# A change to a kernel

A Trainium2 kernel in raw Bass. Each change is traced through the code before it is run; then its result is given, and at the end why.

## The inputs

From the reference program:

~~~python
D_MODEL = 1024
BATCH = 1
SEQ = 256
DEPTH = 1
GRID_W = 64
CTX_LEN = 256
M_HEADS = 8
M_QK_DIM = 64
M_V_DIM = 128
M_QK = M_HEADS * M_QK_DIM
M_V = M_HEADS * M_V_DIM
M_CHUNK = 64
H_HEADS = 8
H_K_DIM = 128
H_V_DIM = 128
H_K = H_HEADS * H_K_DIM
H_V = H_HEADS * H_V_DIM
H_CHUNK = 16
FFN_HIDDEN = 2816
N_MOD = 9
EPS = 1e-6
PROJ_SIZES = (M_QK, M_QK, M_V, M_V, 2 * M_HEADS, 2 * M_HEADS,
              H_K, 2 * H_K, H_V, H_V, D_MODEL, D_MODEL)
DEPTH_2 = 2
D_FF = 2816
NSA_HEADS = 8
NSA_GROUPS = 2
NSA_HPG = NSA_HEADS // NSA_GROUPS
NSA_DH = 64
CMP_BLOCK = 32
CMP_STRIDE = 16
CMP_HIDDEN = 256
SEL_BLOCK = 64
SEL_TOPN = 16
WINDOW = 512
Q_BLOCK = 64
GLA_HEADS = 4
GLA_DK = 128
GLA_DV = 256
GLA_RANK = 16
GLA_TAU = 16.0
GLA_CHUNK = 64
REL_BUCKETS = 32
REL_MAX_DIST = 1024
NEG = -1e30
D_IN = sum(W_IN_SPLITS)
_drawn_inputs = setup_inputs
def setup_inputs(seed=0):
    out = dict(first_inputs(seed))
    for name, value in second_inputs(seed + 1).items():
        if name != "x":
            out[name + "_2"] = value
    return out
def setup_inputs(seed=0):
    import zlib
    import numpy as np
    out = dict(_drawn_inputs(seed))
    spreads = {}
    factors = {'mlstm_norm': 4.247,
     'hgrn_lb_logits': 5.844,
     'hgrn_norm': 2.743,
     'cmp_pos_k_2': 4.309,
     'gla_a_b_2': 2.905,
     'ffn2_norm': 3.015}
    for name, (base, spread) in spreads.items():
        noise = np.random.default_rng([zlib.crc32(name.encode()), seed]).standard_normal(out[name].shape)
        drawn = base * np.exp(spread * noise) if base else spread * noise
        out[name] = jnp.asarray(drawn.astype(out[name].dtype))
    for name, factor in factors.items():
        out[name] = (out[name] * factor).astype(out[name].dtype)
    return out
~~~

## The kernel

This version passes the check below. Parts that the changes do not touch are left out, as marked.

~~~python
import math
import numpy as np
import concourse.bass as bass
from concourse import mybir
from contextlib import ExitStack
F32 = mybir.dt.float32
F32R = mybir.dt.float32r
I32 = mybir.dt.int32
ALU = mybir.AluOpType
ACT = mybir.ActivationFunctionType
AX = mybir.AxisListType
P = 128
D = 1024
KD = D // P
S = 256
ST = S // P
F = 2816
FT = F // P
N = 512
CW = 4
FIRST = 16512
SLOTS = 4
# ... lines 23 to 28 left out
def build(nc, t, out):
    ctx = ExitStack()
    with ctx:
# ... lines 32 to 39 left out
        AT_XT = FIRST + 4 * SLOTS * CW * N
        AT_ARENA = AT_XT + 4 * KD * 2 * S
        def parts(name, at, *shape):
            return nc.alloc_sbuf_tensor_at(name, [P, *shape], F32R, offset=at)
# ... lines 44 to 70 left out
        gT = room(0, FT, 2 * S)
# ... lines 72 to 76 left out
        sum_c = [room(FT * 2 * S, 2, N), room(25600, 2, N)]
        xTl = room(13312, KD, 2 * S)
        xTl_r = parts("xT_low_parts", AT_ARENA + 4 * 13312, KD, 2 * S)
        high = parts("ring_high", AT_ARENA + 4 * 17408, SLOTS, CW * N)
# ... lines 81 to 86 stand in the diff
        cross = room(3072, 2, 2, S)
        both = room(4096, 2, 2, S)
# ... lines 89 to 99 left out
        Hm = room(10240, ST, D)
# ... lines 101 to 106 left out
        hTm_high, hTm_low = (parts(name, AT_ARENA + 4 * at, KD, S) for name, at in (("hTm_high", 17408), ("hTm_low", 19456)))
        hTx_high, hTx_low = (parts(name, AT_ARENA + 4 * at, KD, S) for name, at in (("hTx_high", 10240), ("hTx_low", 13312)))
        yTm_high, yTm_low = (parts(name, AT_ARENA + 4 * at, KD, S) for name, at in (("yTm_high", 6144), ("yTm_low", 8192)))
        part = room(4096, 4, N)
# ... lines 111 to 117 left out
        qh = room(12288, 4, S)
        QP = [room(10240 + 1024 * d, 4, S) for d in range(2)]
        KX = [room(13312 + 2048 * d, 2, 4, S) for d in range(2)]
# ... lines 121 to 130 left out
        rows = xn[:, :, :].rearrange("p a b -> p (a b)")
# ... lines 132 to 201 left out
        r2 = room(7168, ST, D)
        hT_high, hT_low = (parts(name, AT_ARENA + 4 * at, KD, S) for name, at in (("hT_high", 20080), ("hT_low", 22128)))
# ... lines 204 to 222 left out
        pair = [ctx.enter_context(nc.psum_tensor(f"pair{i}", [P, 2, N], F32)) for i in range(4)]
        bank = [pair[i // 2][:, i % 2, :] for i in range(8)]
        acc, trb, misc = bank[0:4], bank[4:6], bank[6:8]
        side = bank[2:4]
# ... lines 227 to 232 left out
        read = [sem(f"chunk_read{i}") for i in range(SLOTS)]
# ... lines 234 to 244 left out
        prod4_done = sem("wide_hidden")
        gh4_done = sem("wide_hidden_high")
# ... lines 247 to 253 left out
        evac = [sem(f"evacuated{i}") for i in range(4)]
        tr_full = sem("transposed")
        tr_out = sem("transposed_out")
# ... lines 257 to 289 left out
        hm_half = sem("matrix_memory_normed")
# ... lines 291 to 319 left out
        side_out = [sem(f"side_products_out{i}") for i in range(2)]
# ... lines 321 to 330 left out
        gm1_sig = sem("second_merge_gate_sigmoid")
# ... lines 332 to 354 left out
        dg_full = sem("diagonal_products")
        kx_done = sem("recurrence_keys")
# ... lines 357 to 366 left out
        class Count:
            def __init__(self):
                self.block = 0
                self.f = self.fstep = self.dn = self.full = self.turn = 0
                self.chunk = self.acc = self.tr = self.bc = self.resid = self.squares = self.sd = self.rstd = self.turned = self.split = self.seq = 0
                self.hn = self.y = self.d = self.e = self.g = self.a = self.p = 0
                self.raw = self.scaled = 0
# ... lines 374 to 380 stand in the diff
                return m
            return FIRST_MIX + layer * (MIX - len(PLAIN)) + sum(i not in PLAIN for i in range(m))
# ... lines 383 to 438 left out
        def _(pe):
            c = Count()
            owed = []
            def mm(o, l, r, start, stop, inc=None):
                m = pe.matmul(o, l, r, start=start, stop=stop)
                if inc is not None:
                    m.then_inc(inc, 1)
                elif owed:
                    m.then_inc(owed.pop(), 1)
            def chunk_wait(n, i=None, per=0):
                pe.wait_ge(loaded[n % SLOTS], up(16 * (n // SLOTS + 1), i, 16 * per))
# ... lines 450 to 554 left out
            def ffn(nt, raw=None, raw_next=False, double=False, bias=False):
# ... lines 556 to 598 left out
                def up_steps(j, f, steps):
                    for half, ks in steps:
                        if f == 0 and half == 0 and raw is None:
                            pe.wait_ge(x_split, c.split - (KD - max(ks.stop, 2) if nt == 4 else 2 - ks.start // 2))
                        o = pair[f % 2][:, half, :]
                        for k in ks:
                            wl, wh = weights(j, 2 * k + half, P)
                            last = half == 1 and k == KD - 1
# ... lines 607 to 618 left out
                def down_tile(j, i):
# ... lines 620 to 626 left out
                    pe.wait_ge(gl4_done if nt == 4 else g_done, c.f + fs[last_chunk] + 1)
# ... lines 628 to 634 stand in the diff
                            pe.wait_ge(prod4_done, c.f + FT)
                        wl, wh = weights(j, 2 * (f % 2) + n, N)
# ... lines 637 to 661 left out
            def down(nt, kt, src):
                for n in range(2):
                    for k in range(kt):
                        q = n * kt + k
                        ch = c.chunk + q // CW
                        if q % CW == 0:
                            chunk_wait(ch)
# ... lines 669 to 712 left out
            def flips(src, u, ready=None, value=None):
                if ready is not None:
                    pe.wait_ge(ready, value)
                for t_ in range(2):
                    if c.tr >= 4:
                        pe.wait_ge(tr_out, c.tr - 3)
                    for j in range(4):
                        m = pe.transpose(turn[c.tr % 4][:, j * P:(j + 1) * P],
                                         src[:, t_, (4 * u + j) * P:(4 * u + j + 1) * P], ident[:, :])
                    m.then_inc(tr_full, 1)
                    c.tr += 1
            def mlstm():
# ... lines 725 to 756 left out
                def values(h):
                    if h >= 1:
                        pe.wait_ge(h_done, h)
                    for d in range(2):
                        pe.wait_ge(pm_done, 2 * h + d + 1)
                        for tt in range(2):
                            keys = [n for n in range(4) if n >= 2 or (n <= tt if d == 0 else n >= tt)]
                            for n in keys:
                                m = pe.matmul(misc[d][:, tt * 129:(tt + 1) * 129],
# ... lines 766 to 788 stand in the diff
                    for i in range(4):
                        g, t_ = divmod(i, 2)
                        n, ts_ = c.acc + i, slice(t_ * P, (t_ + 1) * P)
                        if (part_, i) in between:
                            between[part_, i]()
                        if part_ == 0:
                            bank_wait(n)
                        if i == 0:
                            pe.wait_ge(tr_out, turned - 2 + 2 * part_)
                        for k in range(CW):
                            wl, wh = mix_weights(CW * (2 * part_ + g) + k, slice(0, N), t_ == 0)
                            k_, last = CW * part_ + k, part_ == 1 and k == CW - 1
                            whole = src[0][part_] if type(src[0]) is list else src[0]
                            mm3(acc[n % 4], whole[:, k_, ts_], src[1][:, k_, ts_], wl, wh, k_ == 0, last,
                                acc_full if last else None)
                        if t_:
                            owed.append(read[(c.chunk + 2 * part_ + g) % SLOTS])
                        if raw_next and part_ and i:
                            turn_raw("quad", i - 1, c.acc)
                c.acc += 4
                c.chunk += 4
                c.mix += 4
# ... lines 811 to 840 left out
            def level(hg, l, d):
# ... lines 842 to 845 left out
                if B < 64:
                    if 7 * hg + l:
                        pe.wait_ge(lv_p[d], 7 * hg + l)
                    for i in range(8):
                        st, hh = divmod(i, 4)
                        for half in range(2):
                            ks = slice(st * P + 64 * half, st * P + 64 * half + 64)
                            mm(b[64 * half:64 * half + 64, 64 * i:64 * i + 64], K[:, hh, ks], Q[:, hh, ks],
                               True, True, lv_a[d] if i == 7 and half else None)
                elif B == 64:
                    if hg:
                        pe.wait_ge(half_out, hg)
                    for i in range(8):
                        st, hh = divmod(i, 4)
# ... lines 860 to 862 left out
                else:
                    pe.wait_ge(lv_p[d], 7 * hg + 6)
                    for hh in range(4):
# ... lines 866 to 881 stand in the diff
                    pe.wait_ge(lv_g[d], 9 * hg + 9)
                for hh in range(4):
                    bank_wait(c.acc)
                    for st in range(2):
                        for d in range(2):
                            m = pe.matmul(acc[c.acc % 4][:, st * S:(st + 1) * S],
                                          KX[d][:, 1, hh, st * P:(st + 1) * P], QP[d][:, hh, :],
                                          start=d == 0, stop=d == 1)
                    m.then_inc(acc_full, 1)
# ... lines 891 to 903 stand in the diff
                            mm(acc[c.acc % 4][:, hh * P:(hh + 1) * P], src, vi[:, n, hh * P:(hh + 1) * P],
                               n == 0, n == 3, acc_full if n == 3 and hh == 3 else None)
                    c.acc += 1
            def hgrn():
                pe.wait_ge(permuted, 1)
                def beside(hg, l):
# ... lines 910 to 939 left out
            def bias_toeplitz():
                pe.wait_ge(bias_dma, 32)
                pe.matmul(bank[7][0:H, 0:RW], table, onehot, start=True, stop=True).then_inc(bias_rows, 1)
            def side_wait():
# ... lines 944 to 951 stand in the diff
                return ring_r[:, slot].rearrange("p a b -> p (a b)")[:, at], mix_high(len(mix_chunk) - 2, m)[:, at]
            def group_done():
                owed.append(read[(c.chunk + 1) % SLOTS])
                c.chunk += 2
                c.mix += 2
            def pre_bank():
                if c.pre >= 8:
                    pe.wait_ge(pre_out[c.pre % 8], c.pre // 8)
                c.pre += 1
                return bank[pre_of(c.pre - 1)]
            def pre_settled(banks):
                for n in range(c.pre - 8, c.pre):
# ... lines 964 to 970 stand in the diff
                for part in range(2):
                    if turned is not None:
# ... lines 973 to 979 stand in the diff
                               pre_full if k == KD - 1 else None)
                        if first and part == 0 and b is fs[0][0]:
                            first()
                    for b, ts_ in ts:
                        for k in range(CW * part, CW * part + CW):
                            wl, wh = mix_weights(k, slice(0, width), True)
                            mm3(b[:, 0:width], whole[:, k, ts_], rest[:, k, ts_], wl, wh, k == 0, k == KD - 1,
                                pre_full if k == KD - 1 else None)
                    if part == 0:
                        owed.append(read[c.chunk % SLOTS])
# ... lines 990 to 1001 stand in the diff
                        ts_ = slice(t_ * P, (t_ + 1) * P)
                        for k in range(CW * part, CW * part + CW):
                            wl, wh = mix_weights(k, slice(0, N), n == 0)
                            inc = None
                            if k == KD - 1:
                                inc = side_full
                            elif last and n and k == CW - 1:
                                inc = read[c.chunk % SLOTS]
                            mm3(b, src[0][:, k, ts_], src[1][:, k, ts_], wl, wh, k == 0, k == KD - 1, inc)
# ... lines 1011 to 1028 stand in the diff
                for ht in range(2):
                    mm(b[:, 32 * ht:32 * ht + 32], cmp_part[:, x, ht * P:(ht + 1) * P], sel, True, True,
# ... lines 1031 to 1110 left out
                def values(j):
                    if c.ns + j:
                        pe.wait_ge(ns_h, c.ns + j)
                    pe.wait_ge(ns_pa, 2 * (c.ns + j) + 2)
                    pe.wait_ge(ns_pb, 2 * (c.ns + j) + 2)
                    b = out_bank
                    for kind in range(2):
                        for g, f in enumerate(halves):
                            pe.matmul(b[f, 0:S], vsw[:, 0, kind * P + 64 * g:kind * P + 64 * g + 64],
                                      PT[:, g, kind * 384:kind * 384 + S], start=kind == 0, stop=False)
                    for g, f in enumerate(halves):
                        pe.matmul(b[f, 0:S], vcmp[:, g, :], PT[0:15, g, 768:1024], start=False, stop=False)
                    for kind in range(2):
                        for g, f in enumerate(halves):
                            m = pe.matmul(b[f, P:S], vsw[:, 1, kind * P + 64 * g:kind * P + 64 * g + 64],
                                          PT[:, g, kind * 384 + S:kind * 384 + 384], start=False, stop=kind == 1)
                    m.then_inc(ns_o, 1)
# ... lines 1128 to 1150 left out
            def layer():
                ffn(2, raw=("down", c.resid - 4), raw_next=True, double=not c.layer)
                mix_chunk.append(c.chunk)
                c.mix = 0
                c.split += 4
                c.layer += 1
# ... lines 1157 to 1169 stand in the diff
                pre_group((0,), (0, 1), 16, 280, 280)
                m = c.pre - 3
# ... lines 1172 to 1179 left out
                for n in range(4):
# ... lines 1181 to 1186 left out
                    for k in range(CW):
                        wl, wh = mix_weights(CW * g + k, slice(0, N), t_ == 0)
                        mm3(b, oaT_high[:, k, ts_], oaT_low(k)[:, ts_], wl, wh, k == 0, k == CW - 1,
                            side_full if k == CW - 1 else None)
                    c.side += 1
                    if t_:
# ... lines 1193 to 1200 stand in the diff
                    for n in (c.side - 2, c.side - 1):
                        pe.wait_ge(side_out[n % 2], n // 2 + 1)
                assert c.acc % 4 == 0
# ... lines 1204 to 1217 left out
        def _(act):
# ... lines 1219 to 1337 left out
            def split(b, j):
                ch = block_chunk[b] + j
                act.wait_ge(loaded[ch % SLOTS], 16 * (ch // SLOTS + 1))
                act.activation(high[:, ch % SLOTS, :],
                               ring[:, ch % SLOTS].rearrange("p a b -> p (a b)"), ACT.Copy).then_inc(high_ready, 1)
            def mix_split(l, m):
                ch = mix_chunk[l + 1] + m
                act.wait_ge(loaded[ch % SLOTS], 16 * (ch // SLOTS + 1))
                if l < 0 and m >= 3:
                    if m in (24, 25):
                        act.wait_ge(permuted, 1)
                    before = mix_chunk[0] + (m - 3 if m < 24 else 19 if m < 26 else m - 2 if m < 46 else max(43, m - 4))
                    act.wait_ge(read[before % SLOTS], before // SLOTS + 1)
                for half in (slice(0, 2 * N), slice(2 * N, 4 * N)):
                    act.activation(mix_high(l, m)[:, half], ring[:, ch % SLOTS].rearrange("p a b -> p (a b)")[:, half],
                                   ACT.Copy).then_inc(mix_high_ready, 1)
            def flips_high(dst, u, grid=False):
                for t_ in range(2):
                    act.wait_ge(tr_full, c.tr + 1)
                    o, src = turned_pair(dst, u, t_, turn[c.tr % 4], grid)
                    act.activation(o, src, ACT.Copy).then_inc(tr_high, 1)
                    c.tr += 1
            def ffn(nt, then_ffn=False, then_mix=None, raw=False, double=False):
                def root_take():
                    c.raw += 1
                    act.wait_ge(root_full, c.raw)
# ... lines 1364 to 1372 stand in the diff
                        act.wait_ge(prod4_done, f - 1)
                    act.activation(sil4[:, f % 2, :], pair[f % 2][:, 0, :], ACT.Silu).then_inc(sil4_done, 1)
                def cross_copy(f):
# ... lines 1376 to 1378 left out
                    act.activation(cross[:, f % 2, :, :], pair[f % 2][:, :, S:2 * S], ACT.Copy).then_inc(cross_done, 1)
                def gate(f):
# ... lines 1381 to 1387 left out
                    act.activation(sil2[:, f % 2, :], both[:, f % 2, 0, :], ACT.Silu).then_inc(sil_done, 1)
# ... lines 1389 to 1431 left out
            def mlstm():
# ... lines 1433 to 1443 left out
                for j in range(4):
                    act.wait_ge(pre_full, c.pre + 1)
                    act.activation(km[:, j, :], bank[pre_of(c.pre)][:, :], ACT.Identity,
                                   bias=bF[:, 4 + j:5 + j]).then_inc(pre_out[c.pre % 8], 1)
# ... lines 1448 to 1475 left out
                def sides(last):
                    for n in (last - 1, last):
                        act.wait_ge(side_out[n % 2], n // 2 + 1)
                for s in range(H):
# ... lines 1480 to 1486 left out
                    if s == 5:
# ... lines 1488 to 1497 stand in the diff
                act.activation(ssq[:, :], ssq[:, :], ACT.Sqrt).then_inc(hn_sd, 1)
                mix_split(-1, 21)
                flips_high(hTm_high, 0)
                act.activation(grid_low[:, :, S:2 * S], xTl_r[:, :, S:2 * S], ACT.Copy).then_inc(ctx_kept, 1)
# ... lines 1502 to 1515 left out
            def hgrn():
# ... lines 1517 to 1534 left out
                def query(hg, j):
                    act.wait_ge(acc_full, c.acc + 1)
                    act.activation(qh[:, j, :], acc[c.acc % 4][:, 0:S], ACT.Silu,
                                   bias=bF[:, 8 + 4 * hg + j:9 + 4 * hg + j]).then_inc(evac[c.acc % 4], 1)
# ... lines 1539 to 1653 left out
            def attention():
# ... lines 1655 to 1661 left out
                def turned(j, g):
# ... lines 1663 to 1666 left out
                    act.activation(PT[0:15, g, 768:896], head_banks[g][0][0:15, 384:N], ACT.Copy).then_inc(ns_pa, 1)
                def output(j):
                    act.wait_ge(ns_o, c.ns + j + 1)
                    act.activation(oaT_high[:, j, :], out_bank[:, 0:S], ACT.Copy).then_inc(oa_high, 1)
# ... lines 1671 to 1683 left out
                def values(n):
                    g, t_ = divmod(n, 2)
                    side_take((vb[:, t_, g * N:(g + 1) * N], lambda b: b[:, :], ACT.Identity, rstd[:, t_:t_ + 1]))
                def sigmoid_rest(v, done):
                    for n in (c.side - 2, c.side - 1):
                        act.wait_ge(side_out[n % 2], n // 2 + 1)
# ... lines 1690 to 1698 left out
                def merge_gate_(n, dst, done):
                    g, t_ = divmod(n, 2)
                    side_take((dst[:, t_, g * N:(g + 1) * N], lambda b: b[:, :], ACT.Exp, minus_root[:, t_:t_ + 1]))
                    if n == 3:
                        sigmoid_rest(dst, done)
                def beside(s):
# ... lines 1705 to 1724 stand in the diff
                        decays()
                    if s in (6, 7):
                        c.side += 2 if s == 6 else 1
# ... lines 1728 to 1736 left out
            def layer(l):
# ... lines 1738 to 1745 left out
                act.dma_start(gainC, t["ggain"][l:l + 1].to_broadcast([P, D])).then_inc(layer_in, 16)
# ... lines 1747 to 1762 stand in the diff
                for t_ in range(2):
# ... lines 1764 to 1767 left out
                act.activation(spare[:, :], ident[:, 0:1], ACT.Copy).then_inc(ga_exp, 1)
# ... lines 1769 to 1822 left out
        def _(dve):
# ... lines 1824 to 2000 left out
            def mix_low(l, m, halves=(0, 1)):
                slot = (mix_chunk[l + 1] + m) % SLOTS
                for n in halves:
                    half = slice(2 * n * N, 2 * (n + 1) * N)
                    dve.wait_ge(mix_high_ready, 2 * split_before(l, m) + n + 1)
                    w = ring[:, slot].rearrange("p a b -> p (a b)")[:, half]
                    dve.tensor_tensor(out=ring_r[:, slot].rearrange("p a b -> p (a b)")[:, half], in0=w,
                                      in1=mix_high(l, m)[:, half], op=ALU.subtract).then_inc(mix_low_ready, 1)
            def flips_low(high_, low_, u, grid=False):
                for t_ in range(2):
# ... lines 2011 to 2014 left out
                    dve.tensor_tensor(out=o, in0=src, in1=h, op=ALU.subtract).then_inc(tr_out, 1)
                    c.tr += 1
            def ffn(nt, update, then_ffn=False, then_mix=None, raw=False, double=False, bias=False, double_next=False):
# ... lines 2018 to 2028 left out
                def product_wide(f):
                    dve.wait_ge(sil4_done, f + 1)
                    dve.tensor_tensor(out=gT[:, f, :], in0=sil4[:, f % 2, :], in1=pair[f % 2][:, 1, :],
# ... lines 2032 to 2038 stand in the diff
                    dve.tensor_tensor(out=both[:, f % 2, :, :], in0=pair[f % 2][:, :, 0:S], in1=cross[:, f % 2, :, :],
# ... lines 2040 to 2278 left out
            def hgrn():
# ... lines 2280 to 2342 left out
                for hg in range(2):
# ... lines 2344 to 2350 left out
                    for d in range(2):
                        mix_low(-1, 28 + 8 * hg + 2 * d)
                        for j in range(4):
                            h = 4 * hg + j
# ... lines 2355 to 2361 stand in the diff
                        step(ins)
                        dve.tensor_tensor(out=QP[d], in0=qh, in1=FX[d][:, 0], op=ALU.mult).then_inc(lv_g[d], 1)
# ... lines 2364 to 2370 left out
                    for l in range(LEVELS):
                        for d in range(2):
                            update(hg, l, d)
                            if l < 6:
# ... lines 2375 to 2381 stand in the diff
                            mix_low(-1, LOWS[hg][l])
# ... lines 2383 to 2396 left out
                for tt in range(2):
                    b = acc[c.acc % 4]
                    ins = normed(1, tt, lambda hh, cols: b[:, hh * P:(hh + 1) * P])
                    ins.then_inc(evac[c.acc % 4], 1)
                    dve.wait_ge(evac[c.acc % 4], c.acc // 4 + 1)
                    c.acc += 1
                dve.memset(spare[:, :], 0.0).then_inc(hx_half, 1)
            def merge_second():
# ... lines 2405 to 2409 left out
                for g in range(2):
                    for t_ in range(2):
# ... lines 2412 to 2416 left out
                        dve.wait_ge(evac[n % 4], n // 4 + 1)
# ... lines 2418 to 2453 left out
            def compress_part(x):
                pre_give(lambda b: dve.tensor_copy(cmp_part[:, x, :], b[:, 0:S]))
# ... lines 2456 to 2459 left out
            def attention(l):
                def maxima(j, g):
                    h = PAIRS * g + j
                    if g == 0:
                        dve.wait_ge(ns_s, c.ns + j + 1)
                    if c.ns + j:
                        dve.wait_ge(ns_t, 2 * (c.ns + j - 1) + g + 1)
                    L = Lb[:, g, :]
                    for i, (lo, hi) in enumerate(SEGMENTS):
                        tt = i % 2
                        if i < 4:
                            src = head_banks[g][i // 2][:, (P if tt else 0):(P + S if tt else P)]
                            b = TB[:, h, 0 if tt else P:S]
                        else:
                            src = head_banks[g][0][:, 384 + 16 * tt:384 + 16 * tt + hi - lo]
                            b = TB[:, h, (31 if tt else 159):S:16]
                        ins = dve.tensor_tensor_reduce(L[:, lo:hi], src, b, 1.0, MASK_FLOOR, ALU.add, ALU.max,
                                                       mx[:, g, i:i + 1])
                    step(ins)
                    dve.tensor_scalar(mx[:, g, :], mx[:, g, :], -1.0, None, ALU.mult).then_inc(ns_m, 1)
# ... lines 2480 to 2525 left out
                def collect_far():
# ... lines 2527 to 2535 left out
                    dve.wait_ge(side_out[(c.side - 1) % 2], (c.side - 1) // 2 + 1)
                    dve.wait_ge(side_out[c.side % 2], c.side // 2)
# ... lines 2538 to 2571 left out
                def output_low(j):
                    dve.wait_ge(oa_high, c.ns + j + 1)
# ... lines 2574 to 2583 stand in the diff
                        scale(j, g)
                    beside(2 * j)
# ... lines 2586 to 2590 left out
            def layer(l):
# ... lines 2592 to 2598 stand in the diff
                dve.wait_ge(mix_root_out, c.layer)
                def rooted_take(dst, rows=P, scale=1.0):
                    pre_give(lambda b: dve.scalar_tensor_tensor(out=dst, in0=b[0:rows, 0:S], scalar=scale,
                                                                in1=rootM[0:rows, :], op0=ALU.mult, op1=ALU.mult))
                for x in range(2):
                    def blocks(b):
                        step(dve.tensor_tensor(out=kk_rooted[:, x, :], in0=b[:, 0:S], in1=rootM, op=ALU.mult))
                        for g in range(2):
                            for half in range(2):
                                f = slice(64 * half, 64 * half + 64)
                                src = kk_rooted[64 * g:64 * g + 64, x, 16 * half:16 * half + 240]
                                ins = dve.tensor_tensor(out=KK[f, x, :, 15 * g:15 * g + 15],
                                                        in0=src.rearrange("p (c l) -> p l c", l=16),
                                                        in1=pos[f, x, :].unsqueeze(2).to_broadcast([64, 16, 15]),
# ... lines 2613 to 2632 stand in the diff
                mix_low(l, 13)
                pre_give(lambda b: dve.tensor_copy(kcT[:, 0:15], b[:, 0:15]))
                c.pre += 1
# ... lines 2636 to 2673 left out
                step(normed(0))
# ... lines 2675 to 2683 stand in the diff
                for n in (c.side - 2, c.side - 1):
                    dve.wait_ge(side_out[n % 2], n // 2 + 1)
                def merged(n):
                    g, t_ = divmod(n, 2)
                    part = merge[:, n, :]
                    cols = slice(g * N, (g + 1) * N)
                    dve.wait_ge(gm1_sig, l + 1)
                    side_give(lambda b: dve.tensor_tensor(out=part, in0=b[:, :], in1=r2[:, t_, cols], op=ALU.mult))
                    m = c.side - 1
                    dve.wait_ge(side_out[m % 2], m // 2 + 1)
# ... lines 2694 to 2817 left out
def groups_of(w, col_lists):
    k = w.shape[0] // P
    for cols in col_lists:
        g = np.zeros((P, k, N), np.float32)
        g[:, :, :len(cols)] = w[:, cols].reshape(k, P, len(cols)).transpose(1, 0, 2)
        yield g
def kernel(**inputs):
# ... lines 2825 to 2828 left out
    tiles = []
    def add(w, col_lists):
        for g in groups_of(w, col_lists):
            tiles.extend(g[:, k] for k in range(g.shape[1]))
# ... lines 2833 to 2835 left out
        for part in range(2):
# ... lines 2837 to 2851 left out
        for of, i in order:
# ... lines 2853 to 2872 left out
    WI = np.cumsum([0, 512, 768, 24, 512, 512, D, 16, D, 2 * D])
    QA, KV, GA, QB, KB, VB, AL, RB, GM = WI[:9]
    head_pairs = np.concatenate([np.concatenate([h * 64 + r(64), (h + 4) * 64 + r(64)]) for h in range(4)])
    for l in range(2):
        w2 = v["w_in_2"][l]
        def ffn(a, b, c_):
# ... lines 2879 to 2891 stand in the diff
        add(v["w_branch_gla_2"][l], halves)
# ... lines 2893 to 2896 left out
    for n, at in enumerate((I0, I0 + 8, F0, F0 + 8)):
# ... lines 2898 to 2944 left out
~~~

## The check

Each version is built for the chip and then run in the instruction-level simulator with its race detector on. The run must end, and the outputs must be finite and agree with the reference within bounds. A version can fail by a data race, a semaphore race, a deadlock, NaN or inf, wrong values, a read of memory that it has not written, or a refusal by the build. The simulator fills memory that was never written with NaN and refuses most reads of bytes that still belong to an earlier tile.

## Change 1, to the kernel above

~~~diff
--- before.py
+++ after.py
@@ -81,6 +81,12 @@
         AT_XN = AT_ARENA + 4 * ARENA + 4 * 2 * ST * D
         gh4 = parts("g_high_wide", AT_XN, 2, 2 * S)
         gl4 = parts("g_low_wide", AT_XN + 4 * D, 2, 2 * S)
+        gh4_last = parts("g_high_wide_last", AT_ARENA + 4 * 13312, 2 * S)
+        gl4_last = parts("g_low_wide_last", AT_ARENA + 4 * 13824, 2 * S)
+        def wide_hidden(f):
+            if f == FT - 1:
+                return gh4_last[:, :], gl4_last[:, :]
+            return gh4[:, f % 2, :], gl4[:, f % 2, :]
         gf = room(0, 2, S)
         gh2 = parts("g_high", AT_ARENA + 4 * 1024, 4, S)
         gl2 = parts("g_low", AT_ARENA + 4 * 2048, 4, S)
@@ -374,7 +380,7 @@
                 self.lf = self.ns = self.layer = self.at = self.mod = self.side = self.glo = self.mix = self.trh = self.pre = 0
         block_chunk = []
         mix_chunk = []
-        PLAIN = (4, 5, 8, 9)
+        PLAIN = (3, 5, 7, 9)
         MIX, FIRST_MIX = 40, 52
         def split_before(layer, m):
             if layer < 0:
@@ -628,7 +634,7 @@
                     passes = [(f, t_, n) for f in fs for n in range(2) for t_ in range(nt)] if not last_chunk else \
                              [(f, t_, n) for n in range(2) for t_ in range(nt) for f in fs]
                     for f, t_, n in passes:
-                        gh, gl = (gh4[:, f % 2, :], gl4[:, f % 2, :]) if nt == 4 else (gh2[:, f % 4, :], gl2[:, f % 4, :])
+                        gh, gl = wide_hidden(f) if nt == 4 else (gh2[:, f % 4, :], gl2[:, f % 4, :])
                         if not last_chunk and f == fs[1] and (n, t_) == (0, 0):
                             pe.wait_ge(gl4_done if nt == 4 else g_done, c.f + f + 1)
                         if nt == 4 and f == 0 and n == 1 and t_ == 0:
@@ -766,23 +772,26 @@
                                               Pm[d][:, n, tt * P:(tt + 1) * P], va[:, n, h, :],
                                               start=n == keys[0], stop=n == keys[-1])
                     m.then_inc(pv_full, 1)
+                def first_values():
+                    for n in (c.side - 2, c.side - 1):
+                        pe.wait_ge(side_out[n % 2], n // 2 + 1)
+                    values(0)
                 pre_settled((0, 1, 4, 5, 6))
                 for s in range(H):
                     if s >= 2:
                         values(s - 1)
                     if s % 2 == 0:
                         scores(s)
-                    if s == 1:
-                        for n in (c.side - 2, c.side - 1):
-                            pe.wait_ge(side_out[n % 2], n // 2 + 1)
-                        values(0)
-                    side_pair(both, (2, 3) if s in (0, 2) else (0, 1), last=s != 1)
+                    side_pair(both, (2, 3) if s in (0, 2) else (0, 1), last=s != 1, early=first_values if s == 1 else None)
                 values(H - 1)
                 side_pair(both, between=lambda: flips(Hm, 0, hm_half, 1))
                 pe.wait_ge(p_done, 2 * H)
-                for n in (c.side - 2, c.side - 1):
-                    pe.wait_ge(side_out[n % 2], n // 2 + 1)
-                quad((hTm_high, hTm_low), {(0, 2): lambda: flips(Hm, 1, hm_half, 2)})
+                def second_flips():
+                    for n in (c.side - 2, c.side - 1):
+                        pe.wait_ge(side_out[n % 2], n // 2 + 1)
+                    flips(Hm, 1, hm_half, 2)
+                assert c.acc % 4 == 0
+                quad((hTm_high, hTm_low), {(0, 2): second_flips})
             def quad(src, between, raw_next=False):
                 turned = c.tr + 2
                 for part_ in range(2):
@@ -866,16 +875,17 @@
                         mm(b[:, hh * P:(hh + 1) * P], K[:, hh, d * P:(d + 1) * P], Q[:, hh, P - d * P:S - d * P],
                            True, True, lv_a[d] if hh == 3 else None)
             def diagonal(hg):
-                pe.wait_ge(kx_done, 2 * hg + 2)
                 if hg:
                     pe.wait_ge(dg_out, hg)
-                for i in range(8):
-                    st, hh = divmod(i, 4)
-                    for half in range(2):
-                        ks = slice(st * P + 64 * half, st * P + 64 * half + 64)
-                        for d in range(2):
-                            mm(bank[6][64 * half:64 * half + 64, 64 * i:64 * i + 64], KX[d][:, 0, hh, ks], qh[:, hh, ks],
-                               d == 0, d == 1, dg_full if d and i == 7 and half else None)
+                for hh in range(4):
+                    pe.wait_ge(kx_done, 5 * hg + 2 + hh)
+                    for st in range(2):
+                        at = 64 * (4 * st + hh)
+                        for half in range(2):
+                            ks = slice(st * P + 64 * half, st * P + 64 * half + 64)
+                            for d in range(2):
+                                mm(bank[6][64 * half:64 * half + 64, at:at + 64], KX[d][:, 0, hh, ks], qh[:, hh, ks],
+                                   d == 0, d == 1, dg_full if d and hh == 3 and st and half else None)
             def context(hg):
                 pe.wait_ge(cx_done, hg + 1)
                 for d in range(2):
@@ -891,13 +901,14 @@
                     c.acc += 1
             def head_values(hg):
                 pe.wait_ge(pl_done, hg + 1)
-                for n in range(c.at, c.at + 4):
-                    pe.wait_ge(evac[n % 4], n // 4 + 1)
                 for tt in range(2):
                     if hg and tt:
                         flips(Hx, 0, hx_half, 1)
                     bank_wait(c.acc)
                     for hh in range(4):
+                        m = c.at + hh
+                        if tt == 0:
+                            pe.wait_ge(evac[m % 4], m // 4 + 1)
                         for n in range(4):
                             at = slice(hh * S + tt * P, hh * S + tt * P + P)
                             src = Pl[:, hh, n, tt * P:(tt + 1) * P] if n < 2 else Pc[:, n - 2, at]
@@ -944,8 +955,8 @@
                 if c.side >= 2:
                     pe.wait_ge(side_out[c.side % 2], c.side // 2)
                 return side[c.side % 2]
-            def mix_weights(k, cols, wait):
-                m, slot = c.mix + k // CW, (c.chunk + k // CW) % SLOTS
+            def mix_weights(k, cols, wait, apart=1):
+                m, slot = c.mix + k // CW * apart, (c.chunk + k // CW * apart) % SLOTS
                 if wait and k % 2 == 0:
                     pe.wait_ge(mix_low_ready, 2 * split_before(len(mix_chunk) - 2, m) + k % CW // 2 + 1)
                 at = slice(k % CW * N + cols.start, k % CW * N + cols.stop)
@@ -964,7 +975,7 @@
                     if pre_of(n) in banks:
                         pe.wait_ge(pre_out[n % 8], n // 8 + 1)
             def pre_group(features, tokens=(), rows=P, cols=None, width=N, x=None, span=S, turned=None, between=None,
-                          first=None):
+                          first=None, beside=None):
                 whole, rest = x or x_parts
                 fs = [(pre_bank(), j * P if cols is None else cols) for j in features]
                 ts = [(pre_bank(), slice(t_ * P, (t_ + 1) * P)) for t_ in tokens]
@@ -973,7 +984,7 @@
                         pe.wait_ge(x_split, turned - (0 if part else 2 if span == S else CW))
                     for b, at in fs:
                         for k in range(CW * part, CW * part + CW):
-                            wl, wh = mix_weights(k, slice(at, at + rows), True)
+                            wl, wh = mix_weights(k, slice(at, at + rows), True, 2 if beside else 1)
                             mm(b[0:rows, 0:span], wl, whole[:, k, 0:span], k == 0, False)
                             mm(b[0:rows, 0:span], wh, rest[:, k, 0:span], False, False)
                             mm(b[0:rows, 0:span], wh, whole[:, k, 0:span], False, k == KD - 1,
@@ -990,12 +1001,26 @@
                         if between:
                             pe.wait_ge(x_split, turned)
                             between()
-                group_done()
-            def side_pair(src, tiles=(0, 1), last=True, between=None):
+                        if beside is not None:
+                            at = c.pre
+                            cmp_bank = pre_bank()
+                            compress(beside, 0, cmp_bank)
+                if beside is None:
+                    group_done()
+                    return None
+                owed.append(read[(c.chunk + 2) % SLOTS])
+                compress(beside, 1, cmp_bank)
+                owed.append(read[(c.chunk + 3) % SLOTS])
+                c.chunk += 4
+                c.mix += 4
+                return at
+            def side_pair(src, tiles=(0, 1), last=True, between=None, early=None):
                 for part in range(2):
                     for n, t_ in enumerate(tiles):
                         if between and part and n:
                             between()
+                        if early and not part and n:
+                            early()
                         b = side[(c.side + n) % 2]
                         if part == 0 and c.side + n >= 2:
                             pe.wait_ge(side_out[(c.side + n) % 2], (c.side + n) // 2)
@@ -1011,18 +1036,14 @@
                 if last:
                     group_done()
                 c.side += 2
-            def compress(x):
-                b = pre_bank()
-                for l in range(16):
-                    ch = c.chunk + l // 8
-                    if l % 8 == 0:
-                        chunk_wait(ch)
+            def compress(x, part, b):
+                ch = c.chunk + 1 + 2 * part
+                chunk_wait(ch)
+                for l in range(8 * part, 8 * part + 8):
                     g = slice(32 * (l % 4), 32 * (l % 4) + 32)
                     inc = pre_full if l == 15 else read[ch % SLOTS] if l == 7 else None
                     mm(b[g, 0:S], KK[:, x, l, :],
                        ring[:, ch % SLOTS, l // 2 % CW, (l % 2) * S:(l % 2 + 1) * S], l < 4, l >= 12, inc)
-                group_done()
-                return c.pre - 1
             def compress_sum(x, m):
                 pe.wait_ge(pre_out[m % 8], m // 8 + 1)
                 b = pre_bank()
@@ -1157,13 +1178,11 @@
                 at = c.resid - 4
                 pre_group(range(4), turned=c.split, between=mix_root_row, first=lambda: turn_raw("down", 3, at))
                 pe.wait_ge(mix_root_out, c.layer)
-                pre_group(range(4))
                 pe.wait_ge(layer_in, LAYER * c.layer)
                 pe.wait_ge(layer_masks, 16)
-                first = compress(0)
-                pre_group(range(4))
+                first = pre_group(range(4), beside=0)
+                second = pre_group(range(4), beside=1)
                 compress_sum(0, first)
-                second = compress(1)
                 pre_group(range(4))
                 key_out()
                 compress_sum(1, second)
@@ -1193,8 +1212,8 @@
                         owed.append(read[(c.chunk + g) % SLOTS])
                 c.chunk += 2
                 c.mix += 2
-                pe.wait_ge(tr_out, c.tr)
-                side_pair((hT_high, hT_low))
+                pe.wait_ge(tr_out, c.tr - 2)
+                side_pair((hT_high, hT_low), early=lambda: pe.wait_ge(tr_out, c.tr))
                 c.y += 4
                 side_pair((hT_high, hT_low), between=lambda: flips(y2, 0, y_done, c.y - 2))
                 def sums_settled():
@@ -1364,9 +1383,9 @@
                     act.activation(rootB, bank[5][:, 0:S], ACT.Copy).then_inc(root_out, 1)
                 def hidden_high(f):
                     act.wait_ge(prod4_done, f + 1)
-                    if f >= 2:
+                    if 2 <= f < FT - 1:
                         act.wait_ge(g4_read, f - 1)
-                    act.activation(gh4[:, f % 2, :], gT[:, f, :], ACT.Copy).then_inc(gh4_done, 1)
+                    act.activation(wide_hidden(f)[0], gT[:, f, :], ACT.Copy).then_inc(gh4_done, 1)
                 def gate_wide(f):
                     act.wait_ge(up4_full, f + 1)
                     if f >= 2:
@@ -1488,10 +1507,12 @@
                         sides(11)
                         act.activation(om, om, ACT.Sigmoid).then_inc(hn_gate, 1)
                     if s == 7:
+                        mix_split(-1, 2 * s + 5)
                         sides(15)
                         act.activation(gmx, gmx, ACT.Sigmoid).then_inc(merge_gate, 1)
                         act.activation(grid_high[:, :, S:2 * S], xT_r[:, :, S:2 * S], ACT.Copy).then_inc(ctx_kept, 1)
-                    mix_split(-1, 2 * s + 5)
+                    else:
+                        mix_split(-1, 2 * s + 5)
                 mix_split(-1, 20)
                 head_squares(H - 1)
                 act.wait_ge(hn_var, 1)
@@ -1705,20 +1726,19 @@
                     l = c.layer - 1
                     if s == 6:
                         act.wait_ge(rb_done, c.layer)
+                        for i in range(2):
+                            merge_gate_(i, r2, gm1_sig)
                     for i in range(2):
                         n = 2 * (s % 2) + i
-                        if s != 6:
-                            mix_split(l, 16 + 2 * s + i)
+                        mix_split(l, 16 + 2 * s + i)
                         if s < 2:
                             values(n)
                         elif s < 4:
                             gate(n)
                         elif s < 6:
                             merge_gate_(n, y2, gm_sig)
-                        else:
+                        elif s == 7:
                             merge_gate_(n, r2, gm1_sig)
-                        if s == 6:
-                            mix_split(l, 16 + 2 * s + i)
                     if s == 1:
                         log_decays()
                     elif s == 4:
@@ -1747,16 +1767,16 @@
                 mix_split(l, 2)
                 act.wait_ge(mix_root_full, c.layer)
                 act.activation(rootM, bank[5][:, 0:S], ACT.Copy).then_inc(mix_root_out, 1)
-                mix_split(l, 3)
+                mix_split(l, 4)
                 mix_split(l, 6)
-                mix_split(l, 7)
+                mix_split(l, 8)
                 mix_split(l, 10)
-                c.pre += 13
+                mix_split(l, 11)
+                c.pre += 14
                 compress_act(0)
-                mix_split(l, 11)
                 mix_split(l, 12)
                 mix_split(l, 13)
-                c.pre += 6
+                c.pre += 5
                 compress_act(1)
                 mix_split(l, 14)
                 c.pre += 1
@@ -2032,7 +2052,7 @@
                                       op=ALU.mult).then_inc(prod4_done, 1)
                 def hidden_low(f):
                     dve.wait_ge(gh4_done, f + 1)
-                    dve.tensor_tensor(out=gl4[:, f % 2, :], in0=gT[:, f, :], in1=gh4[:, f % 2, :],
+                    dve.tensor_tensor(out=wide_hidden(f)[1], in0=gT[:, f, :], in1=wide_hidden(f)[0],
                                       op=ALU.subtract).then_inc(gl4_done, 1)
                 def both_sum(f):
                     dve.wait_ge(cross_done, c.f + f + 1)
@@ -2355,7 +2375,7 @@
                             dve.wait_ge(evac[c.acc % 4], c.acc // 4 + 1)
                             k, f = KX[d][:, :, j, :], FX[d][:, :, j, :]
                             keys = dve.tensor_scalar(k, k, omlb[:, d, h:h + 1], None, ALU.mult)
-                            if j == 3:
+                            if d or j == 3:
                                 keys.then_inc(kx_done, 1)
                             ins = dve.tensor_scalar(f, f, omlb[:, d, h:h + 1], lb[:, d, h:h + 1], ALU.mult, ALU.add)
                             c.acc += 1
@@ -2375,7 +2395,7 @@
                                 collect(hg, l, d)
                         if l == 0:
                             mix_low(-1, 31 + 8 * hg)
-                        if l == 3:
+                        if l == 1:
                             context_keys(1).then_inc(cx_done, 1)
                         beside(hg, l)
                         if l in LOWS[hg]:
@@ -2574,10 +2594,10 @@
                     dve.tensor_tensor(out=oaT_low(j), in0=out_bank[:, 0:S], in1=oaT_high[:, j, :],
                                       op=ALU.subtract).then_inc(ns_h, 1)
                 for j in range(PAIRS):
+                    for g in range(2):
+                        maxima(j, g)
                     if j:
                         output_low(j - 1)
-                    for g in range(2):
-                        maxima(j, g)
                     if j == PAIRS - 1:
                         near_operands()
                     for g in range(2):
@@ -2592,7 +2612,6 @@
                 c.layer += 1
                 ffn(2, rooted, then_mix=l, raw=True, double=l == 0)
                 mix_low(l, 2)
-                mix_low(l, 3)
                 dve.memset(KK[:, :, :, 30:32], 0.0)
                 step(dve.memset(Lb[:, :, 768:800], 0.0))
                 dve.wait_ge(layer_in, LAYER * c.layer)
@@ -2613,20 +2632,21 @@
                                                         op=ALU.add)
                         return ins
                     pre_give(blocks)
+                mix_low(l, 4)
                 for j in range(2):
                     rooted_take(kk[:, j, :])
-                mix_low(l, 6)
                 for j in range(4):
                     rooted_take(qa[:, j, :], scale=64 ** -0.5)
+                mix_low(l, 6)
                 compress_part(0)
-                mix_low(l, 7)
-                mix_low(l, 10)
+                mix_low(l, 8)
                 for j in range(4):
                     rooted_take(qhL[:, j, :], scale=128 ** -0.5)
+                compress_part(1)
                 c.pre += 1
+                mix_low(l, 10)
+                mix_low(l, 11)
                 compress_hid(0)
-                compress_part(1)
-                mix_low(l, 11)
                 mix_low(l, 12)
                 for j in range(4):
                     rooted_take(khL[:, j, :])
@@ -2675,9 +2695,10 @@
                 normed(1).then_inc(hn_out, 1)
                 c.hn += 1
                 branch(1)
-                mix_low(l, 32)
+                mix_low(l, 32, (0,))
                 branch(2)
                 flips_low(hT_high, hT_low, 0)
+                mix_low(l, 32, (1,))
                 flips_low(hT_high, hT_low, 1)
                 branch(3)
                 mix_low(l, 33)
@@ -2879,13 +2900,15 @@
             add_ffn(np.concatenate([v[a][l], v[b][l]], 1), v[c_][l], 2)
         ffn("ffn1_w_gate_2", "ffn1_w_up_2", "ffn1_w_down_2")
         kv = [KV + n * P + r(P) for n in range(6)]
-        def add_w1(name):
+        def add_beside(cols, name):
             w1 = v[name][l].reshape(2, 16, 64, S).transpose(0, 2, 1, 3).reshape(P, KD, N)
-            tiles.extend(w1[:, k] for k in range(KD))
-        add(w2, [np.concatenate([kv[0], kv[1], kv[2], kv[4]]), QA + head_pairs])
-        add_w1("cmp_k_w1_2")
-        add(w2, [QB + r(N)])
-        add_w1("cmp_v_w1_2")
+            for g in groups_of(w2, [cols]):
+                for part in range(2):
+                    for of in (g, w1):
+                        tiles.extend(of[:, k] for k in range(CW * part, CW * part + CW))
+        add(w2, [np.concatenate([kv[0], kv[1], kv[2], kv[4]])])
+        add_beside(QA + head_pairs, "cmp_k_w1_2")
+        add_beside(QB + r(N), "cmp_v_w1_2")
         add(w2, [KB + r(N), np.concatenate([kv[3], kv[5], GA + r(24), AL + r(16)]), VB + r(N), VB + N + r(N),
                  RB + r(N), RB + N + r(N), GM + r(N), GM + N + r(N), GM + D + r(N), GM + D + N + r(N)])
         add(v["w_branch_nsa_2"][l][head_pairs], halves)
~~~

### Trace

1. The hunks, in order.
- `gh4_last`, `gl4_last` at arena words 13312 and 13824, chosen by `wide_hidden(f)` for f = 21.
- `PLAIN` goes from (4,5,8,9) to (3,5,7,9).
- Wide down pass reads `wide_hidden(f)`.
- mlstm: `first_values` moves into `side_pair(early=)`; the side waits move to `second_flips`.
- `diagonal`: `kx_done` waited per head. `head_values`: `evac` waited per head.
- `mix_weights` gains `apart`; `pre_group` gains `beside`; `compress` is cut in two parts with chunk ids `c.chunk + 1 + 2 * part`.
- The layer's PE order changes, and so does its `tr_out` wait.
- ACT: `hidden_high` skips `g4_read` for f = 21; the `mix_split` order and `c.pre` steps change.
- DVE: `hidden_low`, `kx_done` increments, `context_keys(1)` at l == 1, `maxima` before `output_low`, `mix_low` and take order, `mix_low(l, 32)` in halves.
- Host: `add_beside` interleaves the projection and w1 tiles.

2. Wide hidden. f = 21 writes words 13312..14335, which lie in `xTl` (13312..17407, k = 0 and 1). Do pending up matmuls still read `xTl`? `hidden_high(21)` waits `prod4_done` 22, the product of tile 21, which needs both finished halves of that last up tile. Matmuls complete in program order on TensorE, as the Trainium skill's TensorE page states, so the up reads are over. The next writer of those words after the down pass is in omitted lines, so that side stays open. `gl4_last` follows `gh4_done` 22, so both names are written before `pe.wait_ge(gl4_done ...)` lets the PE read them.

3. `kx_done`. Per hg, d = 0 increments at j == 3 only, and d = 1 at j = 0..3: five in all. The PE waits 5*hg + 2 + hh: 2, 3, 4, 5 for hg = 0 and 7..10 for hg = 1. Count 2 means d = 0 complete plus d = 1 head 0. DVE is one queue and increments fire at completion. The counts agree.

4. `head_values`: for tt = 0, hh = 0..3 waits `evac` of c.at + hh before the read of that head's columns of `Pc`. All four are passed before tt = 1. Closed.

5. mlstm `early`: it runs at part 0, n = 1, before `side` bank c.side + 1 is used. `values(0)` writes `misc` (banks 6 and 7), not `side` (banks 2 and 3), and c.side is not yet raised, so the waits cover the preceding pair. `second_flips` keeps its side wait before the flips. `quad` at part 0 with i = 0, 1 writes `acc[0]` and `acc[1]` = banks 0 and 1, by the assert c.acc % 4 == 0; i = 2 is bank 2 and comes after that wait. Closed.

6. Host order against `PLAIN`. First group: m = 0, 1. `add_beside` for QA and k: projection part 0 is m = 2, w1 part 0 is m = 3, projection part 1 is m = 4, w1 part 1 is m = 5. For QB and v: 6, 7, 8, 9. KB is 10, 11. ACT splits 2, 4, 6, 8, 10, 11 and DVE lowers the same. `PLAIN` matches, and the w1 chunks are never split.

7. PE call `pre_group(range(4), beside=0)`, entered with c.mix = 2. Part 0, k = 0..3: `k // CW * apart` = 0, so m = 2 and slot = c.chunk % 4. Then `owed.append(read[c.chunk % SLOTS])`, and `compress(0, 0, cmp_bank)` waits chunk c.chunk + 1 and runs l = 0..7. Its first matmul takes the owed increment. At l = 7, `inc` is `read[ch % SLOTS]`, with ch = c.chunk + 1. Slot (c.chunk + 1) % 4 is thereby handed back to the loader.

8. Part 1, k = 4..7. The projection must come from m = 4, so apart must be 2. The argument is `2 if beside else 1`. With beside = 0 the test is on the integer 0, which is false. Is beside perhaps normalised earlier? The other tests read `beside is not None` and `beside is None`, so 0 is a meant value and reaches this line as 0. apart is 1, so m = 2 + 1 = 3 and slot = (c.chunk + 1) % 4.

9. What does the wait admit? `2 * split_before(l, 3) + k % CW // 2 + 1` with three split chunks ahead (0, 1, 2) gives the count at which the first half of m = 4 is low. That count arrives normally, so no hang. The matmuls then take `wl` from `ring_r` in slot c.chunk + 1, the unsplit w1 tiles, and `wh` from `mix_high(l, 3)`, which no `mix_split` wrote for this chunk.

10. Is that slot still held? Its read was signalled at l = 7 of the compress, before all part 1 matmuls. Chunk c.chunk + 5 goes to the same slot, and `loaded`/`read` show a ring of four slots released by `read`. The preceding chunk c.chunk + 4 is released by the first compress matmul. So the load for c.chunk + 5 may start while four features times four k of `wl` reads on that slot remain. Nothing between the load and those reads orders them: the PE has no later increment on that slot before the refill. The loader's lines are omitted, but the `read` semaphores are the handover.

11. The second call, beside = 1, gives apart 2: m = 6 and 8, correct. In the first call the true projection chunk, c.chunk + 2, is never used by a matmul, though its `read` is still posted by `owed`. Head queries then come from wrong weights as well, finite in kind.

12. ACT and DVE counts. PE pre banks: first group as before; call 0 takes four plus one compress bank, call 1 likewise. The compress bank is taken after the four feature banks. DVE takes qa four, `compress_part(0)`, qhL four, `compress_part(1)`, then skips one: same order. The remaining changes look consistent: `maxima` first, and `flips_low` half 0 with the PE waiting c.tr - 2, then c.tr at `early`.

13. Weighing. The fault of steps 8 to 10 is met on every schedule in the first second-model layer. It has two faces: wrong projection weights, and PE reads of a ring slot after its release, against the DMA refill. With the race detector on, the unordered refill should be reported before outputs are compared. Wrong values are the alternative should the refill be ordered by an unseen line. The forecast is a data race on the weight ring.

Verdict before the run: it fails with a data race (chance of passing: 3 in 100).

### Result

The version read memory that it had not written, or went out of bounds.

~~~text
RuntimeError: Attempt to read data for sbuf tensor ring_parts_49 (id: 9) accessed memory that's potentially conflicting with
  - ring (line 33, 
~~~

## Trying a fix

Step 8 found it: `beside=0` selects apart 1, so `ring_parts_49` is read over a `ring` slot; the message is cut there. Repair the `None` test. Another slip: part 1's `for b, at in fs` overwrites `at = c.pre`, returning 384; the bank number needs its own name.

~~~diff
--- before.py
+++ after.py
@@ -985,5 +985,5 @@
                     for b, at in fs:
                         for k in range(CW * part, CW * part + CW):
-                            wl, wh = mix_weights(k, slice(at, at + rows), True, 2 if beside else 1)
+                            wl, wh = mix_weights(k, slice(at, at + rows), True, 1 if beside is None else 2)
                             mm(b[0:rows, 0:span], wl, whole[:, k, 0:span], k == 0, False)
                             mm(b[0:rows, 0:span], wh, rest[:, k, 0:span], False, False)
@@ -1003,5 +1003,5 @@
                             between()
                         if beside is not None:
-                            at = c.pre
+                            cmp_at = c.pre
                             cmp_bank = pre_bank()
                             compress(beside, 0, cmp_bank)
@@ -1014,5 +1014,5 @@
                 c.chunk += 4
                 c.mix += 4
-                return at
+                return cmp_at
             def side_pair(src, tiles=(0, 1), last=True, between=None, early=None):
                 for part in range(2):
~~~

Both calls now take their projection from m = 2, 4 and 6, 8, the chunks that ACT and DVE split. `compress_sum` then waits on `pre_out` of the compress banks, 8 and 13 in the layer's count, instead of index 384, whose count of 49 could stall the PE. Bank order agrees up to sum 14 and sum 20. The remaining risk is in unseen lines: later users of word 13312 and the earlier `context_keys(1)`. A pass is likelier than not. Chance of passing: 82 in 100.

The patched version passed the check.

The run confirms that the two mends suffice together; it was not run on a chip. The `None` test cures the reported fault, adds no wait and gives up neither the interleaving nor any other part of the change. The renamed index was not tested alone, so a stall at count 49 stays unproven. The forecast's agreement at sum 20 relied on the left-out lines of `compress_act`. The printed code shows no further place to mend.

## Why change 1 failed

The rule comes from the message: bytes last written under `ring` may not be read under the parts name. Before the change the two chunks of a projection were adjacent, both were split, and `k // CW` alone found them; `compress` read its own chunks afterwards. The host now puts `w1` between them, `PLAIN` contains 3 to match, and the call `mix_low(l, 3)` is gone, so no `mix_low` writes that chunk through `ring_r`.

The wait does not stop the read. For m = 3 and m = 4 alike `split_before` counts three split chunks in the layer, so it opens when the first half of chunk 4 is lowered.

The repair is no mere silencing. By the code a chip would be harmed: in the second half of the query projection it would take `wl` from compression weights instead of from the low parts of the projection's own weights.

The returned index has its own rule: a value kept for `return` must survive the loops in between. That slip was not the one reported, and no run showed it.

The trace in hindsight. Steps 8 and 9 found the cause, and even said that `wl` comes from "the unsplit w1 tiles". Steps 10 and 13 then chose a race. They did not ask under which name those bytes were written, though the check refuses bytes still owned by another tile. That refusal needs no refill. The early release at `l == 7` makes a refill race possible, but it depends on the left-out loader; the patched version reads `w1` only in `compress`, whose matmul at l = 7 is the last on that chunk and carries the release, so it lacks this race.

Step 12 compared the bank order but missed the returned index. `pre_out[0]` would have to reach 384 // 8 + 1 = 49, about 385 bank uses, so a hang is likely (not run). Step 11's claim of finite wrong values was also not run.

To carry over. When an index becomes an optional argument, test it with `is None` wherever 0 is valid, and check that no loop rebinds the name that holds the value to be returned. Where raw and split chunks share one ring, trace each read to the name that last wrote that slot.
